# A change to a kernel

A Trainium2 kernel in Tile. Each change is traced through the code before it is run; then its result is given, and at the end why.

## The inputs

From the reference program:

~~~python
D_MODEL = 1024
BATCH = 1
SEQ = 256
DEPTH = 2
GRID_W = 64
CTX_LEN = 256
LN_EPS = 1e-5
HEAD_DIM = 64
N_HEADS_A = D_MODEL // (2 * HEAD_DIM)
V_DIM = 2 * HEAD_DIM
QK_W = N_HEADS_A * 2 * HEAD_DIM
V_W = N_HEADS_A * V_DIM
ATTN_OUT = V_W
ATTN_SCALE = HEAD_DIM ** -0.5
Q_BLOCK = 128
ROPE_BASE = 10000.0
ROPE_AXIS_PAIRS = HEAD_DIM // 4
CHUNK = 128
SGU_GROUPS = 4
SGU_W = D_MODEL // 2
SGU_GC = SGU_W // SGU_GROUPS
AB_IN = 2 * QK_W + V_W + 2 * SGU_W
AB_OUT = ATTN_OUT + SGU_W
AB_SPLITS = [QK_W, 2 * QK_W, 2 * QK_W + V_W, 2 * QK_W + V_W + SGU_W]
POOL_WINDOWS = (2, 4, 8, 16)
N_POOL_GROUPS = len(POOL_WINDOWS)
POOL_W = D_MODEL
POOL_GC = POOL_W // N_POOL_GROUPS
P_HEADS = 8
N_KEYS = 128
N_EXPERTS = N_KEYS * N_KEYS
P_TOPK = 16
D_KEY = 256
D_KEY_HALF = D_KEY // 2
PEER_BLOCK = 128
kernel_name = 'hybrid_diffattn_sgu_pool_peer_trunk'
_drawn_inputs = setup_inputs
def setup_inputs(seed: int = 0) -> dict:
    key = jax.random.key(seed)
    ks = jax.random.split(key, 24)
    n_even = (DEPTH + 1) // 2
    n_odd = DEPTH // 2
    beta = (8.0 * DEPTH) ** -0.25
    def nrm(k, shape, s):
        return jax.random.normal(k, shape, jnp.float32) * s
    return {
        'x': nrm(ks[0], (BATCH, SEQ, D_MODEL), 1.0),
        'c': nrm(ks[1], (BATCH, D_MODEL), 1.0),
        'ctx': nrm(ks[2], (BATCH, CTX_LEN, D_MODEL), 1.0),
        'c_ctx': nrm(ks[3], (D_MODEL,), 1.0),
        'ada_w': nrm(ks[4], (DEPTH, D_MODEL, 6 * D_MODEL), 0.5 * D_MODEL ** -0.5),
        'ada_b': nrm(ks[5], (DEPTH, 6 * D_MODEL), 0.02),
        'ln_g': 1.0 + nrm(ks[6], (DEPTH, 2, D_MODEL), 0.05),
        'ln_b': nrm(ks[7], (DEPTH, 2, D_MODEL), 0.02),
        'ab_w_in': nrm(ks[8], (n_even, D_MODEL, AB_IN), D_MODEL ** -0.5),
        'ab_w_out': nrm(ks[9], (n_even, AB_OUT, D_MODEL), beta * AB_OUT ** -0.5),
        'diff_lam': nrm(ks[10], (n_even, 4, HEAD_DIM), 0.1),
        'diff_norm_g': 1.0 + nrm(ks[11], (n_even, V_DIM), 0.05),
        'sgu_ln_g': 1.0 + nrm(ks[12], (n_even, SGU_W), 0.05),
        'sgu_ln_b': nrm(ks[13], (n_even, SGU_W), 0.02),
        'sgu_w': nrm(ks[14], (n_even, SGU_GROUPS, CHUNK, CHUNK), CHUNK ** -0.5),
        'sgu_b': 1.0 + nrm(ks[15], (n_even, SGU_GROUPS, CHUNK), 0.1),
        'pool_w_in': nrm(ks[16], (n_odd, D_MODEL, POOL_W), D_MODEL ** -0.5),
        'pool_w_grp': nrm(ks[17], (n_odd, N_POOL_GROUPS, POOL_GC, POOL_GC), POOL_GC ** -0.5),
        'pool_scale': 1.0 + nrm(ks[18], (n_odd, POOL_W), 0.1),
        'pool_w_out': nrm(ks[19], (n_odd, POOL_W, D_MODEL), beta * POOL_W ** -0.5),
        'peer_wq': nrm(ks[20], (DEPTH, D_MODEL, P_HEADS * D_KEY), D_MODEL ** -0.5),
        'peer_keys': nrm(ks[21], (DEPTH, P_HEADS, 2, N_KEYS, D_KEY_HALF), D_KEY_HALF ** -0.5),
        'peer_u': nrm(ks[22], (DEPTH, N_EXPERTS, D_MODEL), D_MODEL ** -0.5),
        'peer_v': nrm(ks[23], (DEPTH, N_EXPERTS, D_MODEL), beta),
    }
def setup_inputs(seed=0):
    import zlib
    import numpy as np
    out = dict(_drawn_inputs(seed))
    spreads = {}
    factors = {'ada_b': 2.857,
     'diff_lam': 5.657,
     'diff_norm_g': 7.875,
     'sgu_ln_g': 25.37,
     'sgu_ln_b': 48.688,
     'sgu_b': 7.365,
     'pool_scale': 5.159}
    for name, (base, spread) in spreads.items():
        noise = np.random.default_rng([zlib.crc32(name.encode()), seed]).standard_normal(out[name].shape)
        drawn = base * np.exp(spread * noise) if base else spread * noise
        out[name] = __import__('jax').numpy.asarray(drawn.astype(out[name].dtype))
    for name, factor in factors.items():
        out[name] = (out[name] * factor).astype(out[name].dtype)
    return out
~~~

## The kernel

This version passes the check below. Parts that the changes do not touch are left out, as marked.

~~~python
import math
from collections import deque
from contextlib import ExitStack
import numpy as np
import concourse.bass as bass
import concourse.tile as tile
from concourse import mybir
from concourse.masks import make_identity
FT = mybir.dt.float32
FR = mybir.dt.float32r
F16 = mybir.dt.float16
I32 = mybir.dt.int32
# ... lines 13 to 16 left out
PSUM = bass.MemoryType.PSUM
# ... lines 18 to 28 left out
class Build:
# ... lines 30 to 34 left out
        self.held = self.holds = self.credit = 0
    def item(self, src, run, split=True, budget=2.0, lo="v", after=None, own=None, owned=0, early=False, keep=False):
        self.items.append(dict(src=src, run=run, split=split, budget=budget, lo=lo, after=after, own=own, owned=owned, early=early, keep=keep,
                               hold=self.holds))
    def hook(self, fn):
        self.items.append(dict(src=None, run=fn))
    def load(self, it):
        pool, tag, n = (it["own"](), "xraw", 3) if it["early"] else (self.stream, "raw", 4)
        it["raw"] = pool.tile([128, 1024], FT, name=tag, bufs=n)
# ... lines 44 to 48 left out
        hi, lo = self.own(it["own"](), it["owned"]) if it["own"] else [self.stream.tile([128, 1024], FR, name=x, bufs=RING) for x in ("hi", "lo")]
        nc.scalar.activation(hi, it["raw"], AF.Copy)
        eng = nc.vector if it["lo"] == "v" else nc.gpsimd
        eng.tensor_sub(lo, it["raw"], hi.bitcast(FT))
# ... lines 53 to 64 left out
    def settle(self):
        fns, self.next = self.next, []
        for f in fns:
            f()
    def drain(self):
        while self.bg or self.next:
            if self.bg:
                self.bg.popleft()[1]()
            self.settle()
    def run_items(self):
# ... lines 75 to 82 left out
        def ahead(n, most=2):
            for i in range(max(most, n + 1 - self.cut)):
                it = ws[self.cut] if self.cut < len(ws) else None
                if it is None:
                    break
                held = it["hold"] > self.held
                if it["own"]:
                    full = self.cut > n + (3 if it["early"] else 5) or not it["own"]()
                elif it["split"]:
                    full = sum(x["split"] and not x["own"] for x in ws[max(n - 1, 0):self.cut] if x["n"] >= n or x["keep"]) >= RING
                else:
                    full = self.cut > n + 2
                if held or not full:
                    load(self.cut + 4)
                if held or full:
                    break
                self.split(it)
                self.cut += 1
        self.ahead = ahead
        for it in self.items:
            if it["src"] is None:
                it["run"]()
                continue
            self.now = it["n"]
            ahead(it["n"])
            if it["split"]:
                it["run"](it["hi"], it["lo_t"])
            else:
                it["run"](it["raw"])
            self.settle()
            if it["after"]:
                it["after"]()
            self.work(it["budget"])
            for k in ("raw", "hi", "lo_t", "run", "after"):
                it.pop(k, None)
    def lo_engine(self, t):
        return "g" if t < 40 or t % 2 else "v"
    def mm3(self, out, s, m, start, stop):
        mm = self.nc.tensor.matmul
        mm(out, s[0], m[0], start=start, stop=False)
        mm(out, s[0], m[1], start=False, stop=False)
        mm(out, s[1], m[0], start=False, stop=stop)
    def parts(self, hi, lo, src):
        self.nc.scalar.activation(hi, src, AF.Copy)
        self.nc.vector.tensor_sub(lo, src, hi.bitcast(FT))
# ... lines 128 to 134 stand in the diff
        nc.vector.tensor_scalar(y.bitcast(I32), x.bitcast(I32), -0.5, 1597463007.0, op0=OP.mult, op1=OP.add)
        for third in (True, False):
            if w == 1:
                nc.vector.scalar_tensor_tensor(r, y, y, x, op0=OP.mult, op1=OP.mult)
            else:
                nc.vector.tensor_mul(r, y, y)
                nc.vector.tensor_mul(r, r, x)
            if not third:
                nc.vector.tensor_scalar(t, r, -0.5, 1.5, op0=OP.mult, op1=OP.add)
            else:
                nc.vector.tensor_scalar(t, r, 0.375, -1.25, op0=OP.mult, op1=OP.add)
                if w == 1:
                    nc.vector.tensor_scalar(t, t, r, 1.875, op0=OP.mult, op1=OP.add)
                else:
                    nc.vector.tensor_mul(t, t, r)
                    nc.vector.tensor_scalar(t, t, 1.875, None, op0=OP.add)
            nc.vector.tensor_mul(y, y, t)
        return y
    def split_v(self, hi, lo, src):
        self.nc.vector.tensor_copy(hi, src)
        self.nc.vector.tensor_sub(lo, src, hi.bitcast(FT))
    def own(self, pool, n):
        return [pool.tile([128, 1024], FR, name=x, bufs=n) for x in ("xhi", "xlo")]
    def htiles(self):
        hi = [self.hpool.tile([128, 4, 256], FR, name="h", bufs=4) for _ in range(2)]
        lo = [self.hpool.tile([128, 4, 256], FR, name="h", bufs=4) for _ in range(2)]
        return hi, lo
    def h(self, k, s=slice(0, 256)):
        return self.hhi[k // 4][:, k % 4, s], self.hlo[k // 4][:, k % 4, s]
    def norm(self, acc, res, grow, t, x, rows=None):
        self.ln = dict(acc=acc, res=res, grow=grow, t=t, x=x, rows=rows)
    def norm_part(self, nb, c):
        nc, ln = self.nc, self.ln
        t, s = ln["t"][nb], slice(*HALVES[c])
        if c == 0:
            ln["st"] = self.small.tile([128, 2, 6], FT, name="n_st", bufs=2)
        if nb and c:
            nc.vector.bn_stats(ln["st"][:, 0], t[:, :512])
        nc.vector.tensor_mul(t[:, s], ln["acc"][2 * nb + c], ln["grow"][:, s])
        (nc.vector if nb and c else nc.gpsimd).tensor_tensor(t[:, s], t[:, s], ln["res"][nb][:, s], op=OP.add)
        if c == 0:
            return
        for i, h in enumerate(HALVES):
# ... lines 178 to 206 left out
    def to_hT(self, nb, sc, bi, full, late=False):
# ... lines 208 to 211 left out
        s = slice(128 * nb, 128 * nb + 128)
        for q in range(2):
            p = self.pt()
            for k in range(4):
                c = 128 * (4 * q + k)
                nc.tensor.transpose(p[:, 128 * k:128 * k + 128], xh[:, c:c + 128], self.ident)
            act = nb == 0 or q == 1
            for k in range(4):
                kk = 4 * q + k
                if act:
                    nc.scalar.activation(full[q][:, k, s], p[:, 128 * k:128 * k + 128], AF.Identity,
                                         scale=sc[:, kk:kk + 1], bias=bi[:, kk:kk + 1])
                else:
                    nc.vector.tensor_scalar(full[q][:, k, s], p[:, 128 * k:128 * k + 128], sc[:, kk:kk + 1],
                                            bi[:, kk:kk + 1], op0=OP.mult, op1=OP.add)
            hi, lo, x = self.hhi[q][:, :, s], self.hlo[q][:, :, s], full[q][:, :, s]
            if act:
                nc.scalar.activation(hi, x, AF.Copy)
            else:
                nc.vector.tensor_copy(hi, x)
            (nc.gpsimd if nb == 0 and (q or late) else nc.vector).tensor_sub(lo, x, hi.bitcast(FT))
    def hcols(self, l, m, sc, sh):
        nc = self.nc
        g, b = self.lngc[:, l, m], self.lnbc[:, l, m]
        s = self.const.tile([128, 8], FT, name=f"hs{l}{m}")
        t = self.const.tile([128, 8], FT, name=f"hb{l}{m}")
        nc.vector.scalar_tensor_tensor(s, sc, 1.0, g, op0=OP.add, op1=OP.mult)
        nc.vector.scalar_tensor_tensor(t, sc, 1.0, b, op0=OP.add, op1=OP.mult)
        nc.vector.tensor_add(t, t, sh)
        return s, t
    def rowsum_product(self, acc, w_rows, stat, lo="v", order=None, after=None, half=None, early=False, own=None, owned=0, hold=True):
        nc = self.nc
        ks = order or list(range(len(w_rows)))
        last = len(ks) - 1
        depth = min(TAIL, RING + owned)
        tail = []
        def product(i, k, hi, lo_t, nb, cols=HALVES):
            s = again[i, nb] if (i, nb) in again else stat(k, nb)
            again[i, nb] = s
            for part, (x, w) in enumerate(((0, hi), (1, hi), (0, lo_t))):
                for a, b in cols:
                    nc.tensor.matmul(acc[2 * nb + a // 512], s[x], w[:, a:b], start=i == 0 and part == 0, stop=i == last and part == 2)
        again = {}
# ... lines 255 to 261 stand in the diff
                        self.settle_block()
                    product(*x, 0)
                    tail.append(x)
                    if i == EARLY - 1:
                        for x in tail:
                            product(*x, 1)
                        tail.clear()
                        self.release()
                elif half is None or i <= last - depth:
                    product(*x, 0)
                    product(*x, 1)
                else:
                    tail.append(x)
                    product(*x, 0, HALVES[:1 if i >= last - 1 else 2])
                    if i == last:
                        half(0, 0)
                        for x in tail[-2:]:
                            product(*x, 0, HALVES[1:])
                        half(0, 1)
                        for c in range(2):
                            for x in tail:
                                product(*x, 1, HALVES[c:c + 1])
                            if c and hold:
                                self.release(1)
                            half(1, c)
                        tail.clear()
                if not tail:
                    again.clear()
            self.item(w_rows[k], run, lo=lo if i < 8 else "v", after=after,
                      own=own if half and i > last - owned else None, owned=owned)
            if early and i == EARLY - 1:
                self.holds += 1
        if half is not None and hold:
            self.holds += 1
    def ada(self, pool, l, j, kind, dst, fused=False):
        nc = self.nc
        st = {}
        def load(k):
            w = st["w", k] = pool.tile([128, 1024], FT, name="aw", bufs=3)
            nc.sync.dma_start(w, self.a["ada_w"][l, 128 * k:128 * k + 128, 1024 * j:1024 * j + 1024])
        def step(k):
            w = st.pop(("w", k))
            if fused:
                c = self.csil[:, k, 0:1]
                if k == 0:
                    st["acc"] = pool.tile([128, 1024], FT, name="aacc", bufs=1)
                    nc.vector.tensor_scalar(st["acc"], w, c, None, op0=OP.mult)
                else:
                    nc.vector.scalar_tensor_tensor(st["acc"], w, c, st["acc"], op0=OP.mult, op1=OP.add)
                return
            nc.scalar.activation(w, w, AF.Copy, scale=self.csil[:, k, 0:1])
            if k == 0:
                st["acc"] = w
            elif k == 1:
                st["sum"] = pool.tile([128, 1024], FT, name="aacc", bufs=1)
                nc.gpsimd.tensor_tensor(st["sum"], w, st["acc"], op=OP.add)
                st["acc"] = st["sum"]
            else:
                nc.gpsimd.tensor_tensor(st["acc"], w, st["acc"], op=OP.add)
        def end():
            acc = st["acc"]
            if kind == "col":
                p = self.pt()
                for k in range(8):
                    nc.tensor.matmul(p[:, k:k + 1], acc[:, 128 * k:128 * k + 128], self.ones[:, 0:1], start=True, stop=True)
                nc.vector.tensor_add(dst, p[:, :8], self.adabc[:, l, j])
            else:
                w = st["w", 8]
                for c in range(2):
                    s = slice(512 * c, 512 * c + 512)
                    p = self.pt()
                    nc.tensor.matmul(p[0:1], self.ones[:, 0:1], acc[:, s], start=True, stop=True)
                    nc.vector.tensor_add(w[0:1, s], p[0:1], w[0:1, s])
                nc.scalar.dma_start(dst, w[0:1])
        def go(i):
            if i < 8:
                load(i)
            elif kind == "row":
# ... lines 340 to 353 left out
    def build(self):
        nc, tc, a = self.nc, self.tc, self.a
        with ExitStack() as es:
# ... lines 357 to 360 left out
            self.stream = es.enter_context(tc.tile_pool(name="stream", bufs=1))
            self.psum = es.enter_context(tc.tile_pool(name="psum", bufs=1, space=PSUM))
# ... lines 363 to 397 left out
    def first(self):
        nc, tc, a = self.nc, self.tc, self.a
        st = {}
        px, pg, pt_, pl, pe = (ExitStack() for _ in range(5))
        acc = []
        def start():
            P = st["P"] = px.enter_context(tc.tile_pool(name="first", bufs=1))
            G = st["G"] = pg.enter_context(tc.tile_pool(name="gate", bufs=1, side="right"))
            st["hc"] = [P.tile([128, 4, 256], FR, name=f"hc{q}") for q in range(4)]
            st["rope"] = P.tile([128, 2, 2, 256], FT, name="rope")
            st["perm"] = P.tile([128, 128], FT, name="perm")
            st["lam"] = P.tile([128, 4, 64], FT, name="lam")
            st["ng"] = P.tile([128, 1], FT, name="ng")
            st["wsT"] = G.tile([128, 512], FT, name="wsT")
            for n in ("sgu_b", "sgu_ln_g", "sgu_ln_b"):
                st[n] = G.tile([128, 512], FT, name=n)
            st["wsh"] = G.tile([128, 512], FR, name="wsh")
            st["wsl"] = G.tile([128, 512], FR, name="wsl")
            st["cc"] = P.tile([128, 2, 8, 2], FT, name="mod0")
            st["cat"] = [P.tile([128, 12, 256], FR, name=f"cat{i}") for i in range(2)]
            st["uT"] = G.tile([128, 4, 256], FT, name="uT")
            E = st["E"] = pe.enter_context(tc.tile_pool(name="inputs", bufs=1))
            st["in"] = [E.tile([128, 4, 256], FT, name=f"in{q}") for q in range(4)]
        def small_loads(*names):
            for n in names:
                dst, src = st[n], a[dict(wsT="sgu_wT", lam="diff_lam", ng="diff_norm_g").get(n, n)]
                if n == "lam":
                    dst, src = dst.rearrange("p a b -> p (a b)"), src.rearrange("o a b -> o (a b)").to_broadcast([128, 256])
                elif n[:3] == "sgu":
                    src = src.to_broadcast([128, 512])
                nc.scalar.dma_start(dst, src)
        def lams():
            P, lam = st["P"], st["lam"]
            st["ng8"] = P.tile([128, 1], FT, name="ng8")
            nc.vector.tensor_scalar(st["ng8"], st["ng"], 1.0 - LAM_INIT, None, op0=OP.mult)
            sl = st["sl"] = P.tile([128, 4], FT, name="sl")
            scr = P.tile([128, 64], FT, name="lscr")
            for m in range(2):
                nc.vector.scalar_tensor_tensor(scr, lam[:, 2 * m], 1.0, lam[:, 2 * m + 1], op0=OP.mult, op1=OP.mult,
                                               accum_out=sl[:, m:m + 1])
            self.split_v(st["wsh"], st["wsl"], st["wsT"])
        def lam_exp():
            sl = st["sl"]
            nc.scalar.activation(sl[:, 2:4], sl[:, 0:2], AF.Exp)
            st["nlam"] = st["P"].tile([128, 1], FT, name="nlam")
            nc.vector.tensor_sub(st["nlam"], sl[:, 3:4], sl[:, 2:3])
            nc.vector.tensor_scalar(st["nlam"], st["nlam"], -LAM_INIT, None, op0=OP.add)
        self.hook(start)
        for j in range(2):
            for k in range(8):
                def run(hi, lo, j=j, k=k):
                    if k == 0:
                        st["ad"] = [self.pa(), self.pa()]
                    for c in range(2):
                        cs = slice(512 * c, 512 * c + 512)
                        self.mm3(st["ad"][c][0:2], (self.cparts[0][:, k], self.cparts[1][:, k]), (hi[:, cs], lo[:, cs]),
                                 k == 0, k == 7)
                    if k == 7:
                        row = st["G"].tile([2, 1024], FT, name="adrow", bufs=1)
                        for c in range(2):
                            nc.scalar.activation(row[:, 512 * c:512 * c + 512], st["ad"][c][0:2], AF.Copy)
                        if j == 0:
                            self.defer(lambda: self.defer(lambda: self.defer(lambda: columns_of(0, row))))
                        else:
                            columns_of(1, row)
                            nc.vector.tensor_scalar(st["cc"][:, 1], st["cc"][:, 1], 1.0, None, op0=OP.add)
                            self.release(1)
                            modulated(0)
                            self.ahead(self.now, 1)
                            modulated(1)
                self.item(a["ada_w"][0, 128 * k:128 * k + 128, 1024 * j:1024 * j + 1024], run,
                          after=(lambda q=k: inputs(0, [q])) if (j, k) in ((1, 0), (1, 1)) else None,
                          own=(lambda: st["E"]) if k % 2 else None, owned=2, early=k % 2)
        def columns_of(j, row):
            p = self.pt()
            for b in range(8):
                nc.tensor.transpose(p[:, 2 * b:2 * b + 2], row[:, 128 * b:128 * b + 128], self.ident[0:2, 0:2])
            nc.vector.tensor_add(st["cc"][:, j], p[:, :16].rearrange("p (k o) -> p k o", o=2),
                                 self.adabc[:, 0, j][:, :, None].to_broadcast([128, 8, 2]))
        self.holds += 1
        def inputs(o, qs=(0, 1)):
            for q in qs:
                nc.sync.dma_start(st["in"][2 * o + q].rearrange("p k n -> p (k n)"), a["cT" if o else "xT"][q])
        def modulated(q):
            if q == 0:
                self.hhi, self.hlo = self.htiles()
            x, y = st["in"][q], st["in"][q | 2]
            hi = self.hhi[q] if q < 2 else st["hc"][q - 2]
            lo = self.hlo[q] if q < 2 else st["hc"][q]
            for k in range(4):
                kk, o = 4 * (q % 2) + k, q // 2
                sc, sh = st["cc"][:, 1, kk, o:o + 1], st["cc"][:, 0, kk, o:o + 1]
                nc.scalar.activation(hi[:, k], x[:, k], AF.Identity, scale=sc, bias=sh)
                eng = nc.gpsimd if q else nc.vector
                eng.tensor_scalar(y[:, k], x[:, k], sc, sh, op0=OP.mult, op1=OP.add)
            nc.vector.tensor_sub(lo, y, hi.bitcast(FT))
        def others():
            P = st["P"]
            st["ada"] = self.chained([self.ada(P, 0, j, *(("row", self.growd[0][j // 3]) if j in (2, 5) else ("col", self.adac[:, 0, j])),
                                               fused=True) for j in (2, 3, 4, 5)])
        def ada_step(n=1):
            for _ in range(n):
# ... lines 500 to 502 left out
        def hc(k, s=slice(0, 256)):
            return st["hc"][k // 4][:, k % 4, s], st["hc"][2 + k // 4][:, k % 4, s]
# ... lines 505 to 511 left out
        def transposed(hi, lo, outs):
            for o, f in outs:
                for part, (x, y) in enumerate(((0, 0), (0, 1), (1, 0))):
                    for k in range(8):
                        nc.tensor.matmul(o, (hi, lo)[x][:, 128 * k:128 * k + 128], f(k)[y],
                                         start=k == 0 and part == 0, stop=k == 7 and part == 2)
        w = a["w_in"]
        n = 0
        for t in range(4):
            def run(hi, lo, t=t):
                if t == 0:
                    st["gv"] = [self.pa(), self.pa()]
                natural([2 * t, 2 * t + 1], 512, hi, lo,
                        [(st["gv"][nb], lambda k, nb=nb: self.h(k, slice(128 * nb, 128 * nb + 128))) for nb in range(2)], t == 0)
                if t == 3:
                    G = st["G"]
                    gv = G.tile([128, 2, 512], FT, name="gvs")
                    st["vh"] = G.tile([128, 2, 512], FR, name="gvh")
                    st["vl"] = G.tile([128, 2, 512], FR, name="gvl")
                    sm = self.small
                    bn = sm.tile([128, 2, 6], FT, name="n_st", bufs=2)
                    mv = sm.tile([128, 2, 2], FT, name="gv_mv")
                    ve = sm.tile([128, 2], FT, name="gv_ve")
                    for nb in range(2):
                        nc.scalar.activation(gv[:, nb], st["gv"][nb], AF.Gelu_apprx_tanh)
                    def stats():
                        for nb in range(2):
                            nc.vector.bn_stats(bn[:, nb], gv[:, nb])
                            nc.vector.bn_aggr(mv[:, nb], bn[:, nb])
                        nc.vector.tensor_scalar(ve, mv[:, :, 1], EPS, None, op0=OP.add)
                        st["gvr"] = self.rsqrt(ve, 2)
                        self.defer(lambda: affine(0))
                    def affine(nb):
                        nc.vector.scalar_tensor_tensor(gv[:, nb], gv[:, nb], mv[:, nb, 0:1], st["sgu_ln_g"],
                                                       op0=OP.subtract, op1=OP.mult)
                        nc.vector.scalar_tensor_tensor(gv[:, nb], gv[:, nb], st["gvr"][:, nb:nb + 1], st["sgu_ln_b"],
                                                       op0=OP.mult, op1=OP.add)
                        self.split_v(st["vh"][:, nb], st["vl"][:, nb], gv[:, nb])
                        if nb == 0:
                            self.defer(lambda: affine(1))
                    self.defer(lambda: self.defer(lambda: self.defer(stats)))
            self.item(w[n], run, after=[lambda: small_loads("sgu_ln_g"), lambda: inputs(1), lambda: small_loads("sgu_ln_b"),
                                         lambda: small_loads("rope", "perm")][t])
            n += 1
        def spatial(nb):
            p = self.pt()
# ... lines 558 to 565 left out
        for t in range(4):
            def run(hi, lo, t=t):
                if t % 2 == 0:
                    st["gu"] = self.pa()
                transposed(hi, lo, [(st["gu"][:, 256 * (t % 2):256 * (t % 2) + 256], self.h)])
                if t % 2:
                    nc.scalar.activation(st["uT"][:, t - 1:t + 1], st["gu"].rearrange("p (a b) -> p a b", a=2), AF.Gelu_apprx_tanh)
            def after(t=t):
# ... lines 574 to 585 left out
            self.item(w[n], run, after=after)
            n += 1
        def rope(dst, h, p, x):
# ... lines 589 to 591 left out
            def rest():
                pp = self.pt()
                nc.tensor.matmul(pp[:, :256], st["perm"], raw, start=True, stop=True)
                t = T.tile([128, 256], FT, name="rt1", bufs=2)
                nc.vector.tensor_mul(raw, raw, st["rope"][:, x, 0])
                nc.vector.tensor_mul(t, pp[:, :256], st["rope"][:, x, 1])
                nc.vector.tensor_add(t, t, raw)
                self.split_v(dst[0][:, h, :256], dst[1][:, h, :256], t)
            self.defer(rest)
        def scores(g, h, nb):
            T = st["T"]
            s = slice(128 * nb, 128 * nb + 128)
            mx = T.tile([128, 2, 4], FT, name="amx", bufs=3)
            e = []
            q, k = st["q", g], st["k", g]
            for m in range(2):
                ms = slice(64 * m, 64 * m + 64)
                p = self.pt()
                self.mm3(p, (q[0][ms, h, s], q[1][ms, h, s]), (k[0][ms, h], k[1][ms, h]), True, True)
                nc.vector.tensor_reduce(mx[:, m, 0:1], p, axis=AX.X, op=OP.max, negate=True)
                x = T.tile([128, 512], FT, name="ex", bufs=6)
                nc.scalar.activation(x, p, AF.Exp, bias=mx[:, m, 0:1], accum_out=mx[:, m, 2:3])
                nc.vector.reciprocal(mx[:, m, 3:4], mx[:, m, 2:3])
                e.append(x)
            nc.vector.tensor_mul(mx[:, 1, 3:4], mx[:, 1, 3:4], st["nlam"])
            nc.vector.tensor_scalar(e[1], e[1], mx[:, 1, 3:4], None, op0=OP.mult)
            nc.vector.scalar_tensor_tensor(e[0], e[0], mx[:, 0, 3:4], e[1], op0=OP.mult, op1=OP.add)
            st["e", g, h, nb] = e[0]
        def turn(g, h, nb):
            T = st["T"]
            if nb == 0:
                st["aT", g, h] = [T.tile([128, 4, 256], FR, name=f"aT{i}", bufs=2) for i in range(2)]
            e = st.pop(("e", g, h, nb))
            p = self.pt()
            for b in range(4):
                nc.tensor.transpose(p[:, 128 * b:128 * b + 128], e[:, 128 * b:128 * b + 128], self.ident)
            s = slice(128 * nb, 128 * nb + 128)
            aT = st["aT", g, h]
            self.parts(aT[0][:, :, s], aT[1][:, :, s], p.rearrange("p (a b) -> p a b", a=4))
        def mix(g, h):
            T = st["T"]
            aT = st.pop(("aT", g, h))
            v = st["v", g]
# ... lines 635 to 641 stand in the diff
            nc.scalar.activation(st["sq"][:, h], p[:, :256], AF.Square)
            nc.scalar.activation(st["og"][:, h], p[:, :256], AF.Copy, scale=st["ng8"])
        def rms(g):
            T = st["T"]
            p = self.pt()
            sq, o = st["sq"], st["og"]
            for h in range(2):
                for nb in range(2):
                    nc.tensor.matmul(p[:, 2 * h + nb:2 * h + nb + 1], sq[:, h, 128 * nb:128 * nb + 128], self.ones,
                                     start=True, stop=True)
            ms = T.tile([128, 4], FT, name="ms", bufs=2)
            nc.vector.tensor_scalar(ms, p[:, :4], 1.0 / 128, EPS, op0=OP.mult, op1=OP.add)
            rs = self.rsqrt(ms, 4)
            def rest():
                p = self.pt()
                for j in range(4):
                    nc.tensor.transpose(p[:, 128 * j:128 * j + 128], rs[:, j:j + 1].to_broadcast([128, 128]), self.ident)
                nc.vector.tensor_mul(o, o, p.rearrange("p (a b) -> p a b", a=2))
                self.split_v(st["cat"][0][:, 2 * g:2 * g + 2], st["cat"][1][:, 2 * g:2 * g + 2], o)
            self.defer(rest)
        def unit(u):
            if 2 <= u < 18:
                g, r = divmod(u - 2, 4)
                turn(g, r // 2, r % 2)
            if u >= 4 and u % 2 == 0:
                g, r = divmod(u - 4, 4)
                mix(g, r // 2)
            if u >= 7 and u % 4 == 3:
                rms((u - 7) // 4)
            if u < 16:
                g, r = divmod(u, 4)
                scores(g, r // 2, r % 2)
        def units(n=1):
            for _ in range(n):
                if st["unit"] < 20:
                    unit(st["unit"])
                    st["unit"] += 1
# ... lines 679 to 687 stand in the diff
                        T = st["K"]
                        st["k", g] = [T.tile([128, 2, 512], FR, name=f"kT{i}", bufs=2) for i in range(2)]
                        st["q", g] = [T.tile([128, 2, 256], FR, name=f"qT{i}", bufs=2) for i in range(2)]
                    ada_step(2)
# ... lines 692 to 700 stand in the diff
                        pg.close()
                        st["T"] = pt_.enter_context(tc.tile_pool(name="attn", bufs=1))
                self.item(w[n], run, after=after, lo="g")
                n += 1
            for t in range(2):
                def run(hi, lo):
                    st["p"] = self.pa()
                    transposed(hi, lo, [(st["p"][:, :256], self.h)])
                def after(g=g, t=t):
                    ada_step()
                    rope(st["q", g], t, st["p"][:, :256], 1)
                self.item(w[n], run, after=after)
                n += 1
            for t in range(2):
                def run(hi, lo, t=t, g=g):
                    if t == 0:
                        st["wv"] = hi, lo
                        return
                    tiles = st.pop("wv"), (hi, lo)
                    v = st["v", g] = [st["T"].tile([128, 4, 256], FR, name=f"v{i}", bufs=2) for i in range(2)]
                    for b in range(4):
                        p = self.pa()[:, :256]
                        s = slice(128 * (b % 2), 128 * (b % 2) + 128)
                        h = self.h if b < 2 else hc
                        for part, (x, y) in enumerate(((0, 0), (1, 0), (0, 1))):
                            for k in range(8):
                                nc.tensor.matmul(p, h(k, s)[x], tiles[k // 4][y][:, 256 * (k % 4):256 * (k % 4) + 256],
                                                 start=part == 0 and k == 0, stop=part == 2 and k == 7)
# ... lines 729 to 743 stand in the diff
        st["cols"] = columns
        rows = [a["ab_w_out"][128 * k:128 * k + 128] for k in range(12)]
        def stat(k, nb):
            s = slice(128 * nb, 128 * nb + 128)
            return st["cat"][0][:, k, s], st["cat"][1][:, k, s]
        def half(nb, c):
            self.mixed(nb, c, st, acc, 0, st["hs"], st["hb"], (pl, px))
        order = [8, 9, 10, 11, 0, 1, 2, 3, 4, 5, 6, 7]
        left = iter(order)
        def after():
            ada_step()
            units()
            if next(left) == 3:
                assert st["unit"] == 20 and not self.next and not st["ada"]
                st["cols"]()
                pt_.close()
                L = st["L"] = pl.enter_context(tc.tile_pool(name="late", bufs=1))
                st["res"] = [L.tile([128, 1024], FT, name=f"res{i}") for i in range(2)]
                st["grow"] = L.tile([128, 1024], FT, name="grow")
                for i in range(2):
                    nc.sync.dma_start(st["res"][i], a["x"][128 * i:128 * i + 128])
                nc.sync.dma_start(st["grow"], self.growd[0][0].to_broadcast([128, 1024]))
            elif st.get("L") and st["unit"] == 20:
                st["unit"] = 21
                for r in st["res"]:
                    nc.scalar.activation(r, r, AF.Copy, scale=ALPHA)
        self.rowsum_product(acc, rows, stat, order=order, after=after, half=half, lo="g",
                            own=lambda: st.get("L"), owned=2)
    def mixed(self, nb, c, st, acc, l, hs, hb, pools):
        nc, L = self.nc, st["L"]
        if (nb, c) == (0, 0):
            t = [L.tile([128, 1024], FT, name=f"rt{i}") for i in range(2)]
            x = [L.tile([128, 1024], FT, name=f"xh{i}") for i in range(2)]
            st["full"] = [L.tile([128, 4, 256], FT, name=f"hfull{i}") for i in range(2)]
            self.norm(acc, st["res"], st["grow"], t, x)
        self.norm_part(nb, c)
        if (nb, c) == (1, 0):
            for _ in self.norm_end(0):
                pass
        if (nb, c) != (1, 1):
            return
        self.to_hT(0, hs, hb, st["full"], late=True)
        for _ in self.norm_end(1):
# ... lines 787 to 794 left out
    def peer(self, l, then, ready):
        nc, tc, a = self.nc, self.tc, self.a
        st = {}
        pA, pA1, pR, pG, pV, pT = (ExitStack() for _ in range(6))
        acc = []
# ... lines 800 to 829 left out
        def score(h):
            q, ks = st.pop(("q", h)), [x[:, h] for x in st["keys"]]
            p = self.pt()
# ... lines 833 to 907 left out
        def turn():
            R = st["R"]
            for x in range(2):
                p = self.pt()
# ... lines 912 to 914 left out
            p = self.pt()
# ... lines 916 to 942 left out
        def map_product(ch, e2, m):
            p = self.pt()
# ... lines 945 to 960 left out
        def key_tiles(j):
            def run(raw):
                x = raw.rearrange("p (h c k) -> p h c k", h=4, c=2)
                hs = slice(4 * j, 4 * j + 4)
                if j == 0:
                    st["keys"] = [st["R"].tile([128, 8, 2, 128], FR, name=f"keys{i}") for i in range(2)]
                self.parts(st["keys"][0][:, hs], st["keys"][1][:, hs], x)
            self.item(a["keysT"][l, j], run, split=False)
        for j in range(16):
            if j in (1, 2):
                key_tiles(j - 1)
            def run(hi, lo, j=j):
                if j % 2 == 0:
                    st["p"] = self.pa()
                tile_mm(st["p"][:, 256 * (j % 2):256 * (j % 2) + 256], hi, lo)
            def after(j=j):
# ... lines 977 to 980 left out
            self.item(a["wq"][l, j], run, after=after, budget=2.4, lo="g")
# ... lines 982 to 1015 left out
        for t in range(128):
            def run(hi, lo, t=t):
                if t % 2 == 0:
                    st["pp"], st["p"] = st.get("p"), self.pa()
                tile_mm(st["p"][:, 256 * (t % 2):256 * (t % 2) + 256], hi, lo)
                if t % 2 == 0 and t:
                    evacuate(t - 1, st["pp"])
            def after(t=t):
# ... lines 1024 to 1029 left out
            self.item(a["uT"][l, t], run, after=after, budget=2.4, lo=self.lo_engine(t))
# ... lines 1031 to 1043 left out
        def gate_tiles(g):
            n = 1 if g < 0 else 4
            tag = "h0" if g < 0 else "h"
            w = [self.hpool.tile([128, n, 256], FR, name=tag, bufs=2 if g < 0 else 4) for _ in range(2)]
# ... lines 1048 to 1082 left out
        def half(nb, c):
# ... lines 1084 to 1086 left out
            then(nb, c, acc, st["xa"], st["row"], st["ts"], st["V"], (pT, pA, pV))
        self.rowsum_product(acc, rows, stat, order=[*range(64, 128), *range(64)], half=half, own=lambda: st.get("T"), owned=TAIL, hold=False)
# ... lines 1089 to 1091 left out
    def second_start(self, st, nb, c, acc, xa, row, ts, V, pools):
        nc, tc, a = self.nc, self.tc, self.a
        if (nb, c) == (0, 0):
            self.norm(acc, xa, row, ts, ts)
        self.norm_part(nb, c)
        if (nb, c) == (1, 0):
            for _ in self.norm_end(0):
# ... lines 1099 to 1103 left out
        st["px"] = ExitStack()
        P = st["L"] = st["px"].enter_context(tc.tile_pool(name="second", bufs=1))
        full = [V.tile([128, 4, 256], FT, name="aw", bufs=3) for i in range(2)]
        self.to_hT(0, *st["hs"], full)
        for _ in self.norm_end(1):
# ... lines 1109 to 1130 left out
    def second(self, st):
        nc, a = self.nc, self.a
        z, acc = [], []
# ... lines 1134 to 1141 left out
        for nb in range(2):
            def run(hi, lo, nb=nb):
                if nb == 0:
                    st["pm"] = [(hi, lo)]
                    return
                st["pm"].append((hi, lo))
                for g in range(4):
                    p = self.pt()
                    ws = slice(256 * g, 256 * g + 256)
                    for j in range(2):
                        cb = 2 * g + j
                        cs = slice(128 * cb, 128 * cb + 128)
                        for b in range(2):
                            self.mm3(p[:, 256 * j:256 * j + 256], (st["z"][b][0][:, cs], st["z"][b][1][:, cs]),
                                     (st["pm"][b][0][:, ws], st["pm"][b][1][:, ws]), b == 0, b == 1)
                    self.parts(st["m"][0][:, 2 * g:2 * g + 2], st["m"][1][:, 2 * g:2 * g + 2], p.rearrange("p (a b) -> p a b", a=2))
                self.release(1)
            self.item(a["pool_m"][nb], run)
        for t in range(2):
            def run(hi, lo, t=t):
                for gg in range(2):
                    g = 2 * t + gg
                    p = self.pt()
                    for e in range(2):
                        for cb in range(2):
                            o = 512 * gg + 256 * cb + 128 * e
                            self.mm3(p[:, 256 * e:256 * e + 256], (hi[:, o:o + 128], lo[:, o:o + 128]),
                                     (st["m"][0][:, 2 * g + cb], st["m"][1][:, 2 * g + cb]), cb == 0, cb == 1)
                    for e in range(2):
                        k = 2 * g + e
                        nc.scalar.activation(st["yf"][:, k], p[:, 256 * e:256 * e + 256], AF.Copy, scale=self.pscale[:, k:k + 1])
                    self.parts(st["y"][0][:, 2 * g:2 * g + 2], st["y"][1][:, 2 * g:2 * g + 2], st["yf"][:, 2 * g:2 * g + 2])
            self.item(a["pool_w_grp"][t], run)
# ... lines 1175 to 1179 left out
        def half(nb, c):
            self.mixed(nb, c, st, acc, 1, *st["h1"], (st["px"],))
        self.rowsum_product(acc, rows, stat, half=half, own=lambda: st.get("L"), owned=TAIL)
# ... lines 1183 to 1188 left out
    def last(self, nb, c, acc, xa, row, ts, V, pools):
        nc = self.nc
        if (nb, c) == (0, 0):
            self.norm(acc, xa, row, ts, ts, self.lastrows)
# ... lines 1193 to 1267 left out
~~~

## The check

Each version is built for the chip and then run in the instruction-level simulator with its race detector on. The run must end, and the outputs must be finite and agree with the reference within bounds. A version can fail by a data race, a semaphore race, a deadlock, NaN or inf, wrong values, a read of memory that it has not written, or a refusal by the build. The simulator fills memory that was never written with NaN and refuses most reads of bytes that still belong to an earlier tile. Tile gives a tile its slot at its first write; tiles of one tag take their slots in the order in which the code first writes them, while other ready work may be reordered; a deadlock over slots is found when the kernel is built. The race detector takes semaphore waits and drains, with what follows from them, as order. Queue order serves between TensorE's matmuls and transposes, except in the row-tile case below; on another engine it does not order a compute instruction's write after an earlier compute instruction's read, whatever the distance. It also counts as data races, when nothing orders them, two engines on one PSUM bank and 32-partition quadrant, reads included; two matmuls from different row tiles of one tiling mode into one bank and quadrant; and two Pool instructions in which different Q7 cores both read or both write the same 16 partitions, the cores being counted from each operand's start partition. A wait on an engine's compute instruction covers its earlier compute instructions. Most reads of SBUF or PSUM bytes last written under another tensor's name are refused, padding included.

## Change 1, to the kernel above

~~~diff
--- before.py
+++ after.py
@@ -128,7 +128,9 @@
     def pt(self):
         return self.psum.tile([128, 512], FT, name="pt", bufs=4)
     def pa(self):
-        return self.psum.tile([128, 512], FT, name="pa", bufs=4)
+        return self.psum.tile([128, 512], FT, name="pa", bufs=3)
+    def px(self):
+        return self.psum.tile([128, 512], FT, name="px", bufs=1)
     def rsqrt(self, x, w):
         nc, p = self.nc, self.small
         y, t, r = (p.tile([128, 16], FT, name=n, bufs=2)[:, :w] for n in ("rs_y", "rs_t", "rs_r"))
@@ -255,7 +257,7 @@
         for i, k in enumerate(ks):
             def run(hi, lo_t, i=i, k=k):
                 if i == 0:
-                    acc[:] = [self.pa() for _ in range(4)]
+                    acc[:] = [self.pa() for _ in range(3)] + [self.px()]
                 x = i, k, hi, lo_t
                 if early and i < EARLY:
                     if i == EARLY - 1:
@@ -635,7 +637,7 @@
             if h == 0:
                 st["sq"] = T.tile([128, 2, 256], FT, name="sq", bufs=2)
                 st["og"] = T.tile([128, 2, 256], FT, name="og", bufs=2)
-            p = self.pt()
+            p = self.px()
             hs = slice(128 * h, 128 * h + 128)
             for b in range(4):
                 self.mm3(p[:, :256], (v[0][:, b, hs], v[1][:, b, hs]), (aT[0][:, b], aT[1][:, b]), b == 0, b == 3)
@@ -679,9 +681,13 @@
         st["unit"] = 0
         for g in range(4):
             for t in range(2):
-                def run(hi, lo, t=t):
+                def run(hi, lo, t=t, g=g):
                     p = self.pa()
-                    transposed(hi, lo, [(p[:, :256], self.h), (p[:, 256:], hc)])
+                    transposed(hi, lo, [(p[:, :256], self.h)])
+                    if g and t in (0,):
+                        self.settle()
+                        units()
+                    transposed(hi, lo, [(p[:, 256:], hc)])
                     st["p"] = p
                 def after(g=g, t=t):
                     if t == 0:
@@ -692,9 +698,9 @@
                     k = st["k", g]
                     rope(k, t, st["p"][:, :256], 0)
                     self.parts(k[0][:, t, 256:], k[1][:, t, 256:], st["p"][:, 256:])
-                    if g:
+                    if g and t in (1,):
                         units()
-                    elif t:
+                    elif t and not g:
                         lam_exp()
                         for nb in range(2):
                             spatial(nb)
@@ -729,15 +735,16 @@
                         self.parts(v[0][:, b], v[1][:, b], p)
                         if b == 0:
                             self.settle()
-                        if b == 1:
+                        if b in (0,):
                             ada_step()
-                            if g:
-                                units()
+                        if b in (0, 2) and (g or b != 0):
+                            units()
                 def after(g=g, t=t):
                     if t:
                         ada_step()
-                        units()
-                self.item(w[n], run, after=after, lo="g", keep=t == 0)
+                        if 0:
+                            units()
+                self.item(w[n], run, after=after, lo="g" if t == 0 else "g", keep=t == 0)
                 n += 1
         def columns():
             st["hs"], st["hb"] = self.hcols(0, 0, self.adac[:, 0, 4], self.adac[:, 0, 3])
~~~

### Trace

1. Hunks in order.
 - `pa` goes from 4 to 3 slots. A new tag `px` has 1 slot, and `pt` keeps 4.
 - `rowsum_product` takes `acc` as three `pa` tiles plus one `px` tile.
 - `mix` takes its output `p` from `px` instead of `pt`.
 - The k run gains `g=g`. Between its two `transposed` calls it runs `settle()` and `units()` when g ≥ 1 and t = 0.
 - The k after runs `units()` only for t = 1 with g ≥ 1. The `lam_exp` branch becomes `elif t and not g`.
 - The v run does `ada_step()` at b = 0, and `units()` at b = 0 and 2 (for g = 0 only b = 2). The v after loses its `units()`. The `lo` expression still gives "g".

2. PSUM space. A [128, 512] fp32 tile is 2 KiB per partition, one bank. Before: 4 + 4 = 8 banks. After: 4 + 3 + 1 = 8. The Trainium skill's PSUM page gives 8 banks per partition, so the sum fits exactly.

3. Are three `pa` slots enough in the projections? `st["ad"]` and `st["gv"]` hold two each, `gu` one, a k tile one, and each v block one, evacuated by `parts`. With one slot of overlap, at most three are needed at once. In the row product `acc` holds exactly three `pa`. `peer` alternates `st["pp"], st["p"]`, two tiles, before its `acc` is taken. No printed line asks for a fourth tile before an earlier one is released.

4. Unit count. For g = 0 the only call is in the v run at b = 2, giving unit 0. It needs `st["q", 0]`, `st["k", 0]` and `st["T"]`. The pool is entered in the k after of g = 0, and the last rope `rest` is settled after v tile 0's run, so all three exist. For g = 1: k run t = 0 takes unit 1, k after t = 1 unit 2, v b = 0 unit 3, v b = 2 unit 4. g = 2 takes 5 to 8 and g = 3 takes 9 to 12. The total is 13, as before (1 + 3 × 4).

5. Split k projection. `p[:, :256]` completes its group with stop, then the units run, then `p[:, 256:]` starts in the same bank. By the PSUM page a start clears has_written bits over the bank but not data, and the first half accumulates no more. Its values survive. Nothing reads `p` until the after. The inserted unit writes `pt` banks only, so the bank is not shared.

6. Buffers under the moved units. Unit 5 (k run of g = 2) does `turn(0,1,1)` and `scores(1,0,1)`, reading q and k of group 1. `st["k", 2]` reuses group 0's slot in the following after, and group 0's last score was unit 3. Unit 6 does `mix(0,1)`, the last read of `v` of group 0. Group 2's `v` is first written later, in the v run. In unit 8, `mix(1,0)` sets new `st["sq"]` and `st["og"]` while unit 7's `rms(0)` rest is still deferred. That rest captured `o` in `sq, o = st["sq"], st["og"]`, and `og` has two slots. These orders hold.

7. `lam_exp` branch. Formerly it was reached with g = 0 and t = 1, and `t and not g` selects the same case. For g ≥ 1 with t = 0, `elif t and not g` is false, so nothing is repeated. `ada_step()` in the v run still happens once per v tile 1. The count is unchanged.

8. The single `px` slot: who holds it, and when? Through unit 12 each `mix` writes it and the two `nc.scalar.activation` reads of `p` release it, so the `mix` tiles follow one another. The last of these before the rows is `mix(2,0)` in unit 12.

9. The rows. `self.rowsum_product(acc, rows, stat, order=order, after=after, half=half, ...)` has 12 items, last = 11. At item 0 the run does `acc[:] = [self.pa() for _ in range(3)] + [self.px()]`. Is `acc[3]` written at once? It is if 0 ≤ `last - depth`, with `depth = min(TAIL, RING + owned)` and owned = 2. The constants' lines are left out, so RING is bounded by space. While `inputs` is open there are:
 - hc 16384, rope 4096, cat 24576;
 - gate tiles wsT, three sgu, wsh and wsl 12288, uT 4096, adrow 4096;
 - in 16384, two xhi/xlo pairs 16384, xraw 12288;
 - raw 16384 and h 16384.

 The sum is 143360 bytes (140 KiB). Of about 208 KiB usable, 68 KiB remain. A RING entry (`hi` and `lo`) costs 8 KiB, so RING ≤ 8 and depth ≤ 10. Then item 0 satisfies 0 ≤ 11 − 10 and takes the branch `product(*x, 0)`, `product(*x, 1)`. The second writes `acc[2 * nb + a // 512]` = acc[2] and acc[3]. The `px` slot belongs to acc[3] from item 0.

10. When is acc[3] released? Its accumulation stops at i = last, and its reader is `norm_part(1, 1)`, `ln["acc"][2 * nb + c]`, called through `half(1, c)` in item 11's run.

11. What asks for `px` meanwhile? The rows' `after` calls `units()` at each item. Item 0 gives unit 13: turn and scores, with no mix (odd). Item 1 gives unit 14: u ≥ 4 and even, `divmod(10, 4)` = (2, 2), so `mix(2, 1)` with `p = self.px()`. Its first `mm3` needs the slot of acc[3]. Units 16 and 18 do the same with `mix(3, 0)` and `mix(3, 1)`.

12. Can acc[3] be finished without that mix? Order is `[8, 9, 10, 11, 0, ..., 7]`. Items 8 to 11 read `st["cat"]` blocks k = 4 to 7 through `stat`. Blocks 4 and 5 are written by `rms(2)`'s rest (unit 15), which reads `og` and `sq` of `mix(2, 1)`. Blocks 6 and 7 come from `rms(3)` (unit 19), hence from units 16 and 18. So acc[3] waits for cat, cat waits for `mix(2, 1)`, and `mix(2, 1)` waits for the slot that acc[3] holds. One slot gives no way out. Reordering of ready work does not help, because the tag's first writes follow code order and acc[3] comes before `mix(2, 1)`.

13. Did the old code have this cycle? There `mix` used `pt`, with four slots that turned over, and `acc` used all four `pa` slots, which no unit requests. The new sharing creates it.

14. The later products, `peer` and `second`, also take three `pa` and one `px`. No `mix` runs there, so the printed lines show no second cycle.

15. Weighing. The moved units and the split projection hold up in the printed lines. The slot cycle of steps 9 to 12 does not depend on schedule, and the depth bound leaves it in place for every RING that fits. It should be met while Tile assigns slots, before any simulation. The forecast is a deadlock found by the build, at the `px` tile of `mix(2, 1)`.

Verdict before the run: it deadlocks (chance of passing: 3 in 100).

### Result

The version deadlocked.

~~~text
DeadlockException: Deadlock detected!
Tile px_2778 (needed by I-2779, InstMatmult from kernel.py::122) is waiting for a slot of tag 'px' (without tag= or offset=, a tile's tag is its name) of pool 'psum' (bufs=1); all of that tag's slots are held by px_2705.
Tile raw_2882 (needed by I-2883, InstDMACopy from kernel.py::44) is waiting for a slot of tag 'raw' (without tag= or offset=, a tile's tag is its name) of pool 'stream' (bufs=4); all of that tag's slots are held by raw_2690, raw_2696, raw_2748, raw_2813.
If the tiles on a line above must be live at the same time, raise bufs= for their tag or give some of them another tag.
  line 1272, in kernel: program(nc, arrays)
  line 1265, in program: with tile.TileContext(nc) as tc:
~~~

## Trying a fix

Steps 9 to 12 found this cycle. px_2705, the holder, is acc[3], written at row item 0; px_2778, needed by I-2779 (line 122, in mm3), is mix(2, 1)'s output in unit 14. The raw_2882 line follows from it, since the stream stalls. Mixes beside a live acc need another bank.

~~~diff
--- before.py
+++ after.py
@@ -638,5 +638,5 @@
                 st["sq"] = T.tile([128, 2, 256], FT, name="sq", bufs=2)
                 st["og"] = T.tile([128, 2, 256], FT, name="og", bufs=2)
-            p = self.px()
+            p = self.pt() if acc else self.px()
             hs = slice(128 * h, 128 * h + 128)
             for b in range(4):
~~~

The list acc is empty through unit 12, so those mixes keep px. From row item 0 it is filled, and units 14, 16 and 18 take pt, whose four slots turn over and served every mix before the change. PSUM stays at 8 banks, and the moved units and split projection stay. What remains is a second slot fault or race behind the first, perhaps in left-out lines that use pa; the printed buffer counts speak against it. Chance of passing: 88 in 100.

The patched version passed the check.

The run confirms that the slot cycle is gone and that neither a second deadlock nor a race stood behind it; the patched version was not run on a chip. The patch cures the fault for the check. It gives up the separate `px` bank for `mix(2, 1)`, `mix(3, 0)` and `mix(3, 1)`, which share `pt` again. The moved units and the split k projection passed only together.

## Why change 1 failed

The deciding rule comes from the check's text: a tag's tiles are first written in code order, so the mix cannot be moved ahead of `acc[3]`, and a deadlock over slots is found at the build.

On a chip. The build stops while the instructions are being ordered, so no program exists and nothing reaches a chip.

The trace in hindsight. Steps 9 to 12 decided it, and they hold. Recounted: 8 banks, 13 units before the rows, 143360 bytes, RING at most 8, depth at most 10, `divmod(10, 4)` = (2, 2). The values of RING and TAIL are left out. Step 9 bounded the depth by space instead, and the message agrees, since one `px` tile already held the slot. Step 14 rests partly on left-out lines of `peer` and `second`. The patched version supports it, because it keeps three `pa` and one `px` there. It also keeps the moved units and the split k projection, which settles steps 4 to 7 for the check.

To carry over. When a one-slot tag is shared between a long-lived accumulator and a short-lived tile, list every request for the tag between the accumulator's first write and last read. If the accumulator's own inputs depend on one of those requests, the slots deadlock.
